# A change to a kernel

A Trainium2 kernel in raw Bass. Each change is traced through the code before it is run; then its result is given, and at the end why.

## The inputs

From the reference program:

~~~python
D_MODEL = 1024
BATCH = 1
SEQ = 256
DEPTH = 2
HEAD_DIM = 64
ROT_DIM = HEAD_DIM // 4
ROPE_THETA = 500000.0
EPS = 1e-6
Q_BLOCK = 128
A_HEADS = 4
IDX_HEADS = 8
IDX_DIM = 64
INDEX_TOPK = 256
B_HEADS = 4
MOBA_BLOCK = 256
MOBA_TOPK = 3
MOBA_Q_CHUNK = 16
C_HEADS = 4
C_VDIM = 2 * HEAD_DIM
D_FF = 2816
WIDTH_A = A_HEADS * HEAD_DIM
WIDTH_B = B_HEADS * HEAD_DIM
WIDTH_C = C_HEADS * C_VDIM
MIX_WIDTH = WIDTH_A + WIDTH_B + WIDTH_C
IN_SPLITS = (A_HEADS * HEAD_DIM, HEAD_DIM, HEAD_DIM, IDX_HEADS * IDX_DIM, IDX_DIM, IDX_HEADS,
             B_HEADS * HEAD_DIM, B_HEADS * HEAD_DIM, B_HEADS * HEAD_DIM,
             C_HEADS * 2 * HEAD_DIM, C_HEADS * 2 * HEAD_DIM, C_HEADS * C_VDIM,
             D_MODEL, D_MODEL, D_MODEL)
IN_WIDTH = sum(IN_SPLITS)
GDN_HEADS = 8
GDN_DK = 128
GDN_DV = 128
GDN_CONV = 4
CHUNK = 64
CNV_CH = 1024
CNV_K = 31
W_Q = GDN_HEADS * GDN_DK
W_K = GDN_HEADS * GDN_DK
W_V = GDN_HEADS * GDN_DV
W_Z = GDN_HEADS * GDN_DV
W_BETA = GDN_HEADS
def setup_inputs(seed=0):
    out = dict(first_inputs(seed))
    for name, value in second_inputs(seed + 1).items():
        if name != "x":
            out[name + "_2"] = value
    return out
def setup_inputs(seed=0):
    import zlib
    import numpy as np
    out = dict(_drawn_inputs(seed))
    spreads = {}
    factors = {'ffn1_norm_pre_2': 3.247,
     'ffn1_norm_post_2': 4.784,
     'mix_norm_post_2': 3.25,
     'gdn_norm_w_2': 11.846,
     'cnv_pw1_b_2': 4.087,
     'cnv_ln_g_2': 9.733,
     'cnv_ln_b_2': 4.214,
     'ffn2_norm_pre_2': 4.865,
     'ffn2_norm_post_2': 20.233,
     'cnv_b_o_2': 7.399}
    for name, (base, spread) in spreads.items():
        noise = np.random.default_rng([zlib.crc32(name.encode()), seed]).standard_normal(out[name].shape)
        drawn = base * np.exp(spread * noise) if base else spread * noise
        out[name] = __import__('jax').numpy.asarray(drawn.astype(out[name].dtype))
    for name, factor in factors.items():
        out[name] = (out[name] * factor).astype(out[name].dtype)
    return out
~~~

## The kernel

This version passes the check below. Parts that the changes do not touch are left out, as marked.

~~~python
import itertools
import math
from contextlib import ExitStack
import numpy as np
import concourse.bass as bass
from concourse import mybir
F32 = mybir.dt.float32
F32R = mybir.dt.float32r
I32 = mybir.dt.int32
ALU = mybir.AluOpType
ACT = mybir.ActivationFunctionType
AX = mybir.AxisListType
# ... lines 13 to 15 left out
S = 256
QT = S // P
LAYERS = 2
# ... lines 19 to 35 left out
PAIRS = ((7, 8), (9, 10))
# ... lines 37 to 39 left out
FFN_TILES = 4 * PLAIN + len(PAIRS) * PAIR_SLOTS + FB
TURN_ORDER = (0, 1, 2, 3, 4, 5, 6, 8, 7, 10, 9)
SUM_OF = {"M1": 0, "M5": 1, "M6": 2, "M3": 4, "M7": 5, "M2": 6, "M4": 8}
SUM_BANKS = {"M1": 6, "M6": 6, "M7": 6, "M4": 6, "M5": 7, "M3": 7, "M2": 5}
RAW_OF = {"M1": "b11", "M5": "t1", "M6": "t2", "M3": "b22", "M7": "t3", "M2": "b21", "M4": "t4"}
BEHIND = ("M6", "M2")
BLOCK = 4 * 512
# ... lines 47 to 61 left out
T1 = 2 * FFN_TILES + 4 * 7 + 2 * 12 + 16
T2 = 2 * FFN_TILES + 2 * 32 + 24
LOADED = []
for mixer in (T1 - 2 * FFN_TILES, T2 - 2 * FFN_TILES):
# ... lines 66 to 89 left out
    def __init__(self, sem, plan, name, env, once=False):
        self.sem, self.names, self.env, self.count, self.once = sem, [], env, 0, once
        self.plan = plan.setdefault(name, [])
    def did(self, event):
        if event not in self.names:
            self.names.append(event)
        assert not self.plan or self.plan[self.count % len(self.plan)] == event, event
        self.count += 1
        return 1
    def at(self, event, lay=None):
        if event not in self.plan:
            self.env.missing.append((self, event))
            return 1
        lay = 0 if self.once else self.env.lay if lay is None else lay
        return lay * len(self.plan) + self.plan.index(event) + 1
# ... lines 105 to 123 left out
def program(nc, a, out, plan):
    env = Env()
    counted = bool(plan)
    env.lay, env.missing = 0, []
    tracks = {}
    with ExitStack() as ctx:
        def sb(name, shape, dt=F32):
            return ctx.enter_context(nc.sbuf_tensor(name, [P] + shape, dt))[:]
        def sem(name):
            return ctx.enter_context(nc.semaphore(name))
# ... lines 134 to 169 left out
        W = sb("W", [WIDE])
# ... lines 171 to 197 left out
        out_done = sem("output_written")
        pro_pe, pro_act, pro_dve, pro_pool = (track("setup_" + e, True) for e in ("products", "scalar", "vector", "pool"))
        names = ("norm", "mix", "soft")
        first = {n: [track(f"first_{n}_{e}") for e in ("products", "scalar", "vector", "pool")] for n in names}
        first["ffn"] = [track(f"first_ffn_{e}") for e in ("products", "scalar", "vector")]
        second = {n: [track(f"second_{n}_{e}") for e in ("products", "scalar", "vector", "pool")] for n in
# ... lines 204 to 209 stand in the diff
            return ap.unsqueeze(2).to_broadcast([ap.shape[0], ap.shape[1], n])
        def bank(b, at=0, to=512):
            return PS[:, b, at:to]
        def stage1(lay, i):
            return 3 * lay + i
        def stage2(lay, i):
            return 3 * LAYERS + 3 * lay + i
# ... lines 217 to 221 left out
        block = ctx.enter_context(nc.Block())
# ... lines 223 to 244 left out
        raw = {n: view(BLOCK) for n in ("b11", "b12", "b21", "b22", "t1", "t2")}
        low_of = {n: lows[:, i * BLOCK:(i + 1) * BLOCK] for i, n in enumerate(raw)}
        raw["t3"], low_of["t3"] = raw["b12"], low_of["b12"]
        raw["t4"], low_of["t4"] = sq.rearrange("p k s -> p (k s)"), low_t4
# ... lines 249 to 252 left out
        tail = slice(2 * PAIRS[1][0] * S, FB * S)
# ... lines 254 to 309 left out
        def blocks_landed(s, p):
            return 32 * (len(PAIRS) * ffn_number(s) + p + 1)
        def load_block(sp, p, name, gate, up):
            ks = slice(4 * (name[1] == "2"), 4 * (name[1] == "2") + 4)
            c = PAIRS[p][name[2] == "2"] * CHUNK
            dst = raw[name].rearrange("p (k n) -> p k n", k=4)
            sp.dma_start(dst[:, :, 0:CHUNK], gate[:, ks, c:c + CHUNK]).then_inc(blocks_in[name], 16)
            sp.dma_start(dst[:, :, CHUNK:2 * CHUNK], up[:, ks, c:c + CHUNK]).then_inc(blocks_in[name], 16)
        def load_ffn(sp, t, ff, tag, lay, gate, up, down, mixer, before, between):
# ... lines 319 to 330 left out
            blocks = (("b11", "M1"), ("b12", "M7"), ("b22", "M3"), ("b21", "M2"))
# ... lines 332 to 353 left out
        def load_step(sp, t, w, name, c, n):
# ... lines 355 to 360 left out
            elif name == "VB":
# ... lines 362 to 367 left out
        @block.sync
        def _(sp):
            load_x(sp, 0)
            before = None
            for lay in range(LAYERS):
                t = Tiles(lay * T1)
                for half in range(2):
# ... lines 375 to 381 left out
                    load_ffn(sp, t, first["ffn"], f"f{half}", lay, kmajor(a["ffn_w_gate"][lay, half]),
                             kmajor(a["ffn_w_up"][lay, half]), a["ffn_w_down"][lay, half],
                             (first["mix"], lay) if half == 1 else None, before, lambda: None)
                    before = (first["ffn"], f"f{half}", lay, 1)
                assert t.k == T1
            for lay in range(LAYERS):
                t = Tiles(lay * T2 + LAYERS * T1)
                for half in range(2):
                    if half == 1:
                        w = kmajor(a["mix_w_in_2"][lay])
                        for n_, (name, c, n) in enumerate(MIX2_TILES):
                            load_step(sp, t, w, name, c, n)
                            if name == "QKV0":
                                load_post(sp, stage2(lay, 1), lay, "mix_norm_post_2")
# ... lines 396 to 398 left out
                    w = kmajor(a[f"ffn{half + 1}_w_in_2"][lay])
                    def between(lay=lay, half=half):
                        load_post(sp, stage2(lay, 2 * half), lay, f"ffn{half + 1}_norm_post_2")
                        if half == 0:
                            load_ba(sp, lay)
                    load_ffn(sp, t, second["ffn"], f"f{half}", lay, w[:, :, 0:DFF], w[:, :, DFF:2 * DFF],
                             a[f"ffn{half + 1}_w_out_2"][lay], (second["mix"], lay) if half == 1 else None, before, between)
                    before = (second["ffn"], f"f{half}", lay, 1)
                assert t.k == T2
# ... lines 408 to 481 left out
        def high(e, t, n=1):
            for _ in range(n):
                e.wait_ge(landed[t.load_slot()], t.landed())
                e.wait_ge(used, t.number() + 1)
                dst, src = part_views(t, wh)
                act_(dst, src, ACT.Copy).then_inc(hi_ready, 1)
                t.k += 1
        def low(e, t, n=1, engine=None):
            for _ in range(n):
                e.wait_ge(hi_ready, t.number() + 1)
                dst, src = part_views(t, wl)
                (engine or v_).tensor_tensor(dst, src, part_views(t, wh)[0], ALU.subtract).then_inc(lo[t.slot()], 1)
                t.k += 1
        def low_ready(pe, t, i=0):
            pe.wait_ge(lo[t.slot(i)], t.turn(i) + 1)
# ... lines 497 to 502 stand in the diff
            return ap.rearrange("p (i n) -> p i n", i=2)
        def high_sum(e, t, ff, s, tag, p, n):
            u = SUM_OF[n]
            sum_ready(e, ff, s, tag, p, n)
            e.wait_ge(used, t.number(u) + 1)
            dst, src = wp[:, :, t.slot(u), :], by_planes(raw[RAW_OF[n]])
# ... lines 509 to 513 left out
        def low_sum(e, t, n, half=None):
            u = SUM_OF[n]
            e.wait_ge(hi_ready, t.number(u + (half if n in BEHIND else 0)) + 1)
            dst, src, highs = by_planes(low_of[RAW_OF[n]]), by_planes(raw[RAW_OF[n]]), wp[:, :, t.slot(u), :]
# ... lines 518 to 548 left out
        act_ = nc.scalar.activation
# ... lines 550 to 582 left out
        def pe_down_tok(pe, t, tiles, lhs, ready, sig, by_half=False, between=lambda: None, inner=lambda: None,
# ... lines 584 to 603 left out
            for q in range(1 if by_half else QT):
                for i in range(AHEAD):
# ... lines 606 to 609 left out
                    elif i == AHEAD - 1:
# ... lines 611 to 639 left out
        def pe_sum_product(pe, t, ff, tag, p, n, part, start):
# ... lines 641 to 644 left out
            for k in range(4):
# ... lines 646 to 648 left out
                if k == 0:
                    one.then_inc(used, 2 if n in ("M3", "M4") else 1)
            ins.then_inc(ff[0].sem, ff[0].did(f"{tag}.{n}.{p}"))
        def pe_ffn(pe, t, ff, s, tag, first_at, by_half=False, between=lambda: None, down_at=None, inner=lambda: None):
# ... lines 653 to 692 left out
            def two_chunks(p):
# ... lines 694 to 701 left out
                product("M3", sum_part(1, 0))
# ... lines 703 to 705 left out
                product("M7", sum_part(0, 1))
# ... lines 707 to 727 left out
            def ready(c):
                for at, (one, other) in zip((0, FRONT), PAIRS):
                    if c == at + 1:
                        turn(other)
                    elif c == at + 2:
# ... lines 733 to 738 left out
        def pe_mix1(pe, t, tr, so, s, lay):
# ... lines 740 to 795 left out
            def after(name, m):
                if (name, m) == ("QI", 2):
                    turn("SA")
                elif (name, m) == ("VB", 2):
                    turn("QI")
                elif (name, m) == ("BB", 0):
                    index(0)
                elif (name, m) == ("QC", 0):
                    index(2)
                elif (name, m) == ("QC", 2):
                    turn("BB")
                elif (name, m) == ("KC", 0):
                    index(4)
                elif (name, m) == ("KC", 2):
                    turn("QC")
            def free(name):
                if name == "QI":
                    pe.wait_ge(tr[1].sem, tr[1].at("cp.VC"))
                elif name == "VB":
                    pe.wait_ge(tr[1].sem, tr[1].at("cp.KI"))
                    pe.wait_ge(tr[2].sem, tr[2].at("y.SA"))
                elif name == "BB":
                    pe.wait_ge(tr[1].sem, tr[1].at("cp.QI"))
                elif name == "QC":
                    pe.wait_ge(tr[1].sem, tr[1].at("cp.VB"))
                elif name == "KC":
# ... lines 822 to 849 left out
            for j in range(len(UNITS) + 2):
# ... lines 851 to 887 left out
                if j >= 2:
# ... lines 889 to 898 left out
                    for m, kb in order:
                        if gr == "A":
                            v, r, blk = va[:, kb, :], slice((m // 2) * HD, (m // 2 + 1) * HD), m % 2
                        elif gr == "B":
# ... lines 903 to 938 left out
        m2 = second["mix"]
        dl = second["delta"]
        cv = second["conv"]
# ... lines 942 to 1014 left out
        def pe_delta(pe, t):
# ... lines 1016 to 1035 left out
            for g in range(2):
                q_, k_, v_h = (lambda h, c, o_=o_: heads[:, o_ + 4 * g + h, c * P:(c + 1) * P] for o_ in (0, 8, 16))
                for c in range(QT):
# ... lines 1039 to 1046 left out
                    elif c == 0:
# ... lines 1048 to 1172 left out
        def pe_setup2(pe, c):
# ... lines 1174 to 1184 left out
            elif c == FRONT - 1:
                pe.wait_ge(pro_act.sem, pro_act.at("cols2.1"))
        @block.tensor
        def _(pe):
            pe.sem_inc(used, AHEAD)
            pe_setup(pe)
            for lay in range(LAYERS):
                env.lay = lay
                t = Tiles(lay * T1)
                s = stage1(lay, 0)
                pe_ffn(pe, t, first["ffn"], s, "f0", 1, inner=lambda: pe_xt(
                    pe, s + 1, 0, sqt, lambda h: pe.wait_ge(xn_made, 4 * env.lay + 1 + h)))
                pe_mix1(pe, t, first["mix"], first["soft"], s + 1, lay)
                pe_ffn(pe, t, first["ffn"], s + 2, "f1", 1, False, lambda: pe_xt_ffn(pe, s + 3, 0),
                       (lambda c: pe_setup2(pe, c)) if lay == LAYERS - 1 else None)
            for lay in range(LAYERS):
                env.lay = lay
                t = Tiles(lay * T2 + LAYERS * T1)
                s = stage2(lay, 0)
                pe_ffn(pe, t, second["ffn"], s, "f0", 2, True)
                pe_xt_mix(pe, s + 1, LAYERS + lay)
                pe_mix2(pe, t, s + 1)
                pe_ffn(pe, t, second["ffn"], s + 2, "f1", 2,
# ... lines 1208 to 1212 left out
        def act_rstd(e, tr, tag, src, scale, eps, n, i=0, ready=None, name=None):
            r_ = rstd[:, i, 0:n]
            act_(r_, src, ACT.Ln, bias=consts[:, eps:eps + 1], scale=scale).then_inc(
                tr[1].sem, tr[1].did(f"{tag}.ln"))
            e.wait_ge(tr[1].sem, tr[1].at(f"{tag}.ln"))
            act_(r_, r_, ACT.Exp, scale=-0.5).then_inc(
# ... lines 1219 to 1223 left out
        def act_xh(e, s, q, ks, gain):
            for k in ks:
                e.wait_ge(xt_done, 8 * s + 4 * q + k // 2 + 1)
                act_(xh[:, k, q * P:(q + 1) * P], xt_bank(s, q, k), ACT.Identity, scale=gain(k)).then_inc(xh_made, 1)
        def act_sum(e, tr, name, col, src, spare, scale):
            act_(spare, src, ACT.Square, scale=scale, accum_out=ss[:, col:col + 1]).then_inc(tr[1].sem, tr[1].did(name))
        def act_root(e, tr, lay, made, tag, col, n=1, bias=None):
# ... lines 1231 to 1234 left out
            if bias is None:
                ins = act_(r_, r_, ACT.Exp, scale=-0.5)
            else:
                ins = act_(r_, r_, ACT.Exp, scale=-0.5, bias=bias)
            ins.then_inc(tr[1].sem, tr[1].did(tag + ".rstd"))
        def act_post(e, tr, lay, tag, q, made, scale=1.0):
# ... lines 1241 to 1243 left out
            act_sum(e, tr, f"{tag}.ss{q}", 2 + q, PS[:, 2 * q:2 * q + 2, :].rearrange("p b n -> p (b n)"),
                    act2.rearrange("p a q c -> p (a q c)"), scale * D ** -0.5)
            act_root(e, tr, lay, f"{tag}.ss{q}", f"{tag}.{q}", 2 + q, 1, consts[:, 2:3])
        def act_post_by_half(e, tr, lay, tag, made):
# ... lines 1248 to 1259 left out
            act_(r_, r_, ACT.Exp, scale=-0.5, bias=consts[:, 2:3]).then_inc(tr[1].sem, tr[1].did(f"{tag}.1.rstd"))
        def act_mix_in(e, t, tr, s, gain, post=None):
# ... lines 1262 to 1276 left out
            else:
# ... lines 1278 to 1285 left out
                for b in (2, 3):
                    act_(tok(sqt, b), tok(x, b), ACT.Copy, scale=rs[:, 1:2]).then_inc(xn_made, 1)
            act_xh(e, s, 1, range(KB), gain)
        def act_ffn(e, t, ff, tr, s, tag, gain, post=None, midway=lambda: None, more=1, chunk=lambda c: None,
# ... lines 1290 to 1328 left out
            def silu_of(c, q, src):
                if c >= 2:
                    e.wait_ge(ff[0].sem, ff[0].at(f"{tag}.ht{c - 2}"))
                act_(act2[:, c % 2, q, :], src, ACT.Silu, scale=rs[:, q:q + 1]).then_inc(ff[1].sem, ff[1].did(f"{tag}.g{c}.{q}"))
            def turned(c):
                e.wait_ge(ff[0].sem, ff[0].at(f"{tag}.ht{c}"))
                act_(hh[:, 2 * c * S:(2 * c + 2) * S], bank(4), ACT.Copy).then_inc(
                    ff[1].sem, ff[1].did(f"{tag}.hh{c}"))
            def kept(dst, n, name, p):
                e.wait_ge(ff[0].sem, ff[0].at(f"{tag}.{n}.{p}"))
                act_(dst, bank(SUM_BANKS[n]), ACT.Copy).then_inc(ff[1].sem, ff[1].did(f"{tag}.{name}.{p}"))
            def sums_high():
# ... lines 1341 to 1346 stand in the diff
                    silu(c - 1)
                kept(m1s, "M1", "m1s", p)
                hi(p, "M3")
                kept(m5s, "M5", "m5s", p)
                hi(p, "M7")
                kept(u2s, "M6", "u2s", p)
# ... lines 1353 to 1377 left out
            for c in range(2, PLAIN - 1):
                silu(c - 1)
                high(e, t, 2)
                turned(c - 1)
                chunk(c)
                if c == 4:
                    sums_high()
# ... lines 1385 to 1390 stand in the diff
            hi(0, "M6")
# ... lines 1392 to 1398 stand in the diff
            hi(1, "M5")
            hi(1, "M6")
            two_chunks(1, *PAIRS[1])
            tables(LN_EXP)
            midway()
            high(e, t, FB - FRONT - 5 + more)
        def act_mix1(e, t, tr, so):
# ... lines 1406 to 1417 left out
            def take(name):
                e.wait_ge(tr[0].sem, tr[0].at("t." + name))
                at = 0
                for to, n, r in HEADS_OUT[name]:
# ... lines 1422 to 1425 left out
                    else:
                        ins = act_(dst, src, ACT.Identity, scale=small[:, 6 * env.lay + r:6 * env.lay + r + 1])
# ... lines 1428 to 1440 left out
            act_(wi, sa[:, :, 448:456], ACT.Copy, scale=float((8 * 64) ** -0.5)).then_inc(tr[1].sem, tr[1].did("cp.WI"))
# ... lines 1442 to 1476 left out
            def gate(parts=2):
# ... lines 1478 to 1481 left out
                act_(hidb(2 * k, 2), bank(2 + k % 2), ACT.Tanh, scale=0.5).then_inc(so[1].sem, so[1].did(f"gate{k}"))
# ... lines 1483 to 1542 left out
        def act_mix2(e, t):
# ... lines 1544 to 1551 left out
            def root(j):
# ... lines 1553 to 1555 left out
                act_(bank(4), bank(4), ACT.Exp, scale=-0.5).then_inc(m2[1].sem, m2[1].did(f"l2.{j}.rstd"))
            def gated(num):
                e.wait_ge(m2[0].sem, m2[0].at(f"p.GLU_G{num}"))
                for b in range(4):
                    if num and b == 0:
                        e.wait_ge(m2[2].sem, m2[2].at(f"glu.{num - 1}.3"))
                    act_(gth[:, b, :], bank(2 + b // 2, b % 2 * S, (b % 2 + 1) * S), ACT.Tanh, scale=0.5,
# ... lines 1563 to 1565 left out
            act_(ab[0:8, 1, :], PS[0:8, 4, 0:S], ACT.Tanh, scale=0.5).then_inc(m2[1].sem, m2[1].did("cp.BETA"))
            high(e, t, 3)
            e.wait_ge(m2[2].sem, m2[2].at("absa"))
            act_(lg[AROWS, 1, :], lg[AROWS, 0, :], ACT.Exp, scale=-1.0).then_inc(m2[1].sem, m2[1].did("sp.e"))
# ... lines 1570 to 1577 left out
            act_(ngtok, bank(4, 0, 16).rearrange("p (t h) -> p t h", t=QT), ACT.Copy, scale=-1.0).then_inc(m2[1].sem, m2[1].did("ngtok"))
# ... lines 1579 to 1604 left out
        def act_delta(e, t, last_silu):
# ... lines 1606 to 1612 left out
            def fill(read_first=False):
# ... lines 1614 to 1617 left out
                if m == 3:
# ... lines 1619 to 1622 left out
                    else:
                        ins = act_(hidb(4 * num, 4), both_banks(0), ACT.Tanh, scale=0.5)
# ... lines 1625 to 1640 left out
            for g in range(2):
# ... lines 1642 to 1683 left out
                if g == 1:
                    e.wait_ge(cv[0].sem, cv[0].at("mean.sum"))
                    act_(bank(6, 0, S), bank(6, 0, S), ACT.Copy, scale=1.0 / D).then_inc(cv[1].sem, cv[1].did("mean"))
# ... lines 1687 to 1690 left out
                act_(q_, q_, ACT.Square, scale=P * EPS ** 0.5).then_inc(dl[1].sem, dl[1].did(f"{g}.qsq"))
# ... lines 1692 to 1703 left out
            def root(i):
                e.wait_ge(dl[0].sem, dl[0].at(f"os{i}"))
                z = bank(NORM_BANKS[i])
                act_(z, z, ACT.Ln, bias=consts[:, 3:4], scale=1.0 / P).then_inc(dl[1].sem, dl[1].did(f"o{i}.ln"))
                e.wait_ge(dl[1].sem, dl[1].at(f"o{i}.ln"))
                act_(z, z, ACT.Exp, scale=-0.5).then_inc(dl[1].sem, dl[1].did(f"o{i}.rstd"))
# ... lines 1710 to 1716 left out
            act_(r_, r_, ACT.Ln, bias=consts[:, 1:2], scale=1.0 / D).then_inc(cv[1].sem, cv[1].did("ln.ln"))
# ... lines 1718 to 1722 left out
            act_(r_, r_, ACT.Exp, scale=-0.5).then_inc(cv[1].sem, cv[1].did("ln.rstd"))
# ... lines 1724 to 1746 left out
            for k in range(KB):
                bo = env.g2[:, k, B_O:B_O + 1]
                act_(sq[:, k, :], hidb(KB + k), ACT.Identity, scale=bo, bias=bo).then_inc(m2[1].sem, m2[1].did(f"bo{k}"))
# ... lines 1750 to 1757 left out
        @block.scalar
        def _(e):
# ... lines 1760 to 1783 left out
            for lay in range(LAYERS):
                env.lay = lay
                t = Tiles(lay * T1, t.k - T1 if lay else 0, PART_WIDTHS)
                tr = first["norm"]
                s = stage1(lay, 0)
                g1 = cols1[:, :, 3 * lay:3 * lay + 3]
                act_ffn(e, t, first["ffn"], tr, s, "f0", lambda k: g1[:, k, 0:1], None, decays if lay == 0 else lambda: None,
                        1, angles if lay == 0 else lambda c: None)
                act_mix_in(e, t, tr, s + 1, lambda k: g1[:, k, 1:2])
                act_mix1(e, t, first["mix"], first["soft"])
                act_ffn(e, t, first["ffn"], tr, s + 2, "f1", lambda k: g1[:, k, 2:3], None,
                        middle=cols2_made if lay == LAYERS - 1 else lambda: None)
                assert t.k == T1 + 1
            e.wait_ge(pro_act.sem, pro_act.at("cols2.1"))
            post = None
            for lay in range(LAYERS):
# ... lines 1800 to 1802 left out
                t = Tiles(lay * T2 + LAYERS * T1, 1)
                tr, ff, mx = second["norm"], second["ffn"], second["mix"]
                s = stage2(lay, 0)
                def post_of(tag, track_, made, scale=1.0, by_half=False, lay=lay):
                    at = lambda b: (track_.sem, track_.at(f"{made}.{b}", lay))
                    return lambda q: (act_post_by_half(e, second["norm"], lay, tag, at) if by_half and q else
                                      act_post(e, second["norm"], lay, tag, q, at, scale))
                act_ffn(e, t, ff, tr, s, "f0", lambda k: g2[:, k, G_F1:G_F1 + 1], post, act_ba)
                if lay == 0:
                    e.wait_ge(pro_dve.sem, pro_dve.at(f"half{LAYERS - 1}"))
                act_mix_in(e, t, tr, s + 1, lambda k: g2[:, k, G_MX:G_MX + 1], post_of("pf0", ff[0], "f0.dn", by_half=True))
                act_mix2(e, t)
                act_ffn(e, t, ff, tr, s + 2, "f1", lambda k: g2[:, k, G_F2:G_F2 + 1], post_of("pmix", mx[0], "out", 0.5),
                        more=0 if lay == LAYERS - 1 else 1)
                post = post_of("pf1", ff[0], "f1.dn")
# ... lines 1818 to 1841 left out
        def dve_post(e, tr, tag, loaded, lay, by_half=False):
# ... lines 1843 to 1849 left out
            def added(q):
                e.wait_ge(tr[1].sem, tr[1].at(f"{tag}.{q}.rstd", lay))
                for b in (2 * q, 2 * q + 1):
                    e.wait_ge(tr[2].sem, tr[2].at(f"{tag}.s{b}", lay))
                    v_.scalar_tensor_tensor(tok(x, b), bank(b), rs[:, 2 + q:3 + q], tok(x, b), ALU.mult,
                                            ALU.add).then_inc(x_upd, 1)
            return gained, added
        def dve_residual(e, track_, made, lay):
            def added(q):
                for b in (2 * q, 2 * q + 1):
                    e.wait_ge(track_.sem, track_.at(f"{made}.{b}", lay))
                    v_.scalar_tensor_tensor(tok(x, b), bank(b), 0.5, tok(x, b), ALU.mult, ALU.add).then_inc(x_upd, 1)
# ... lines 1862 to 1882 left out
        def dve_ffn(e, t, ff, tr, s, tag, gain, update=None, midway=lambda: None, chunk=lambda c: None):
# ... lines 1884 to 1922 left out
            def own(name):
                e.wait_ge(ff[2].sem, ff[2].at(f"{tag}.{name}"))
            q0, q1, front, back = slice(0, P), slice(P, S), slice(0, 4), slice(4, KB)
            def sums0():
                e.wait_ge(tr[1].sem, tr[1].at(f"{tag}.ss1"))
                v_.tensor_tensor(sq, xh, xl, ALU.add).then_inc(ff[2].sem, ff[2].did(f"{tag}.S0"))
            def sums1():
                own("S0")
                v_.tensor_tensor(sq[:, back, q1], sq[:, front, q1], sq[:, back, q1], ALU.add).then_inc(
                    ff[2].sem, ff[2].did(f"{tag}.S1"))
            def sums3():
                own("S1")
                v_.tensor_tensor(sq[:, front, q1], sq[:, front, q0], sq[:, front, q1], ALU.subtract).then_inc(
                    ff[2].sem, ff[2].did(f"{tag}.S3"))
            def sums2():
                own("S3")
                v_.tensor_tensor(sq[:, front, q0], sq[:, back, q1], sq[:, front, q0], ALU.subtract).then_inc(
                    ff[2].sem, ff[2].did(f"{tag}.S2"))
            def sums4():
                own("S2")
# ... lines 1943 to 1948 left out
            def block(p, n, a_, b_):
                v_.tensor_tensor(raw[n], raw[a_], raw[b_], ALU.subtract).then_inc(
                    ff[2].sem, ff[2].did(f"{tag}.{n.upper()}.{p}"))
            def block1(p):
                e.wait_ge(blocks_in["b11"], blocks_landed(s, p))
                e.wait_ge(blocks_in["b12"], blocks_landed(s, p))
                block(p, "t1", "b12", "b11")
            def block2(p):
# ... lines 1957 to 1965 stand in the diff
                    own("sl1")
                else:
                    e.wait_ge(ff[0].sem, ff[0].at(f"{tag}.M4.{p - 1}"))
# ... lines 1969 to 1974 stand in the diff
            def summed(p, dst, a_, b_, product, copy, name):
                e.wait_ge(ff[0].sem, ff[0].at(f"{tag}.{product}.{p}"))
                e.wait_ge(ff[1].sem, ff[1].at(f"{tag}.{copy}.{p}"))
                v_.tensor_tensor(dst, a_, b_, ALU.add).then_inc(ff[2].sem, ff[2].did(f"{tag}.{name}.{p}"))
            def two_chunks(p, c, d):
# ... lines 1980 to 1989 stand in the diff
                    turned(c - 1)
                summed(p, bank(7), bank(7), u2s, "M3", "u2s", "c12")
                low_whole(p, "M4", "T4")
                summed(p, m5s, bank(6), m5s, "M7", "m5s", "c22")
                t.k += PAIR_SLOTS
                gated_of(d, 0, bank(7, CHUNK, 2 * CHUNK))
                low(e, t, 1)
                own(f"c22.{p}")
# ... lines 1998 to 2000 left out
                own(f"c11.{p}")
# ... lines 2002 to 2021 left out
            low_whole(0, "M1", "T1")
            turned(PLAIN - 2)
            low_whole(0, "M5", "T2")
            block4(0)
            two_chunks(0, *PAIRS[0])
            for c in range(PLAIN - 1, CHUNKS + 1):
                chunk(c)
            low(e, t, 1)
            block1(1)
# ... lines 2031 to 2037 stand in the diff
            low_whole(1, "M1", "T1")
            low_whole(1, "M5", "T2")
            two_chunks(1, *PAIRS[1])
            midway()
            low(e, t, FB - FRONT - 5)
        def dve_index(e, tr, j):
# ... lines 2044 to 2046 left out
            for i, h in enumerate(hs):
# ... lines 2048 to 2051 left out
                else:
                    ins = v_.scalar_tensor_tensor(isc[q], src, wi[:, q, h:h + 1], isc[q], ALU.mult, ALU.add)
                step(e, tr, ins, name)
            if j in (1, 5):
                v_.tensor_tensor(isc[q], isc[q], cmask[:, S - nk:S], ALU.add).then_inc(tr[2].sem, tr[2].did(f"isc{q}"))
                hold(e, "vector", tr[2].sem, tr[2].at(f"isc{q}"))
        def dve_topk(e, tr, q, r):
# ... lines 2059 to 2065 left out
            if r == TOPK // 8 - 1:
# ... lines 2067 to 2069 left out
                step(e, tr, v_.tensor_tensor(ibias[q], ibias[q], cmask[:, S - nk:S], ALU.add), f"ibias{q}")
        def dve_mix1(e, tr, so, lay):
            def squares(name):
                n, c = NORMED[name], TURNED.index(name) % 2
                e.wait_ge(tr[1].sem, tr[1].at("sq." + name))
                v_.tensor_reduce(head_ss[:, c, 0:QT * n // HD], sqh(c, n).rearrange("p t (h d) -> p (t h) d", d=HD), AX.X,
                                 ALU.add).then_inc(tr[2].sem, tr[2].did("ss." + name))
# ... lines 2077 to 2110 left out
            def rotated(name):
# ... lines 2112 to 2116 left out
                for h0, h1 in ((0, 5), (6, 7)) if name == "SA" else ((0, 8),):
                    z = y[:, :, h0:h1, 0:16]
                    ins = v_.tensor_tensor(z, z, by_sin[:, :, h0:h1, :], ALU.add)
# ... lines 2120 to 2141 left out
            for j, (gr, q) in enumerate(UNITS):
# ... lines 2143 to 2146 left out
                for c in range(2):
                    src = bank((6 if j == 0 else 4) + c, 0, 2 * nk).rearrange("p (i n) -> p i n", i=2)
                    ins = v_.scalar_tensor_tensor(z[:, 2 * c:2 * c + 2, :], src, HD ** -0.5, bc(mask, 2), ALU.mult, ALU.add)
# ... lines 2150 to 2156 left out
                elif j < 6:
# ... lines 2158 to 2181 left out
            for b in range(4):
                e.wait_ge(tr[0].sem, tr[0].at(f"yb.{b}"))
                v_.scalar_tensor_tensor(blk2(merged, b), hidb(8 + 2 * b, 2), 1.0, bank(4 + b), ALU.add, ALU.mult).then_inc(
                    tr[2].sem, tr[2].did(f"mb{b}"))
            dve_parts(e, so, ol, oT1, oh, "oh", "ol", (2, 3))
            def gate(n, h0, b0, b):
                e.wait_ge(tr[0].sem, tr[0].at(f"y{n}.{b}"))
                step(e, tr, v_.scalar_tensor_tensor(bank(b0 + b), hidb(h0 + 2 * b, 2), 1.0, bank(b0 + b), ALU.add, ALU.mult),
                     f"g{n}{b}")
            for b in range(4):
                gate("a", 0, 0, b)
                v_.tensor_tensor(blk2(merged, b), blk2(merged, b), bank(b), ALU.add).then_inc(tr[2].sem, tr[2].did(f"ma{b}"))
            for b in range(4):
# ... lines 2195 to 2198 left out
                v_.tensor_tensor(bank(4 + b), bank(4 + b), blk2(merged, b), ALU.add).then_inc(tr[2].sem, tr[2].did(f"mc{b}"))
# ... lines 2200 to 2213 left out
        def dve_angles(e, c):
# ... lines 2215 to 2220 left out
            if c == 3:
# ... lines 2222 to 2225 left out
                step(e, pr, v_.tensor_scalar(red, ang, 1.0 / TWO_PI, magic, ALU.mult, ALU.add), "turns0")
                step(e, pr, v_.tensor_scalar(red, red, magic, None, ALU.subtract), "turns")
            elif c == 4:
                for i, part in enumerate((c1, c2, c3)):
                    step(e, pr, v_.scalar_tensor_tensor(ang, red, -part, ang, ALU.mult, ALU.add), f"red{i}")
            elif c == 5:
                step(e, pr, v_.tensor_scalar(red, ang, lim, -lim, ALU.min, ALU.max), "redsin")
                step(e, pr, v_.scalar_tensor_tensor(ang, red, -1.0, red, ALU.mult, ALU.max), "absang")
                step(e, pr, v_.tensor_scalar(red2, ang, -1.0, math.pi / 2, ALU.mult, ALU.add), "angles")
            elif c == 6:
# ... lines 2236 to 2238 left out
                v_.tensor_reduce(lsum.rearrange("p (l a) -> p l a", l=LAYERS), lp, AX.X, ALU.add).then_inc(
                    pro_dve.sem, pro_dve.did("lsum"))
        def dve_lambda(e):
# ... lines 2242 to 2244 left out
            for l in range(LAYERS):
                step(e, pr, v_.tensor_tensor(lam[:, l:l + 1], l2[:, l, 0:1], l2[:, l, 1:2], ALU.subtract), f"lam{l}")
                step(e, pr, v_.tensor_scalar(lam[:, l:l + 1], lam[:, l:l + 1], lam_init[l], None, ALU.add), f"lami{l}")
# ... lines 2248 to 2262 left out
        def dve_conv(e, n0, n1):
            for n in range(n0, min(n1, 2 * TAPS * 4)):
# ... lines 2265 to 2269 left out
                if tap == 0:
# ... lines 2271 to 2273 left out
                    ins = v_.tensor_scalar(part, src, w, env.g2[:, b, W_B:W_B + 1], ALU.mult, ALU.add)
                else:
                    e.wait_ge(cv[2].sem, cv[2].at(f"cv.{hf}.{tap - 1}.{b4}"))
                    ins = v_.scalar_tensor_tensor(conv[:, b, :] if tap == TAPS - 1 else part, src, w, part, ALU.mult, ALU.add)
# ... lines 2278 to 2284 left out
        def dve_mix2(e, lay):
# ... lines 2286 to 2290 left out
            def gated(num):
                e.wait_ge(m2[1].sem, m2[1].at(f"gth.{num}.3"))
                step(e, m2, v_.tensor_scalar(gth, gth, 1.0, 0.5, ALU.add, ALU.mult), f"sg{num}")
                e.wait_ge(m2[0].sem, m2[0].at(f"p.GLU_A{num}"))
                for b in range(4):
                    did(v_.scalar_tensor_tensor(glu[:, 4 * num + b, TAPS - 1:], bank(b // 2, b % 2 * S, (b % 2 + 1) * S),
                                                env.g2[:, 4 * num + b, B_A:B_A + 1], gth[:, b, :], ALU.add,
                                                ALU.mult), f"glu.{num}.{b}")
            def short(n, b0s=(0, 2)):
                e.wait_ge(m2[1].sem, m2[1].at(f"cp.QKV{n}"))
                for b0 in b0s:
                    for tap in range(CTAPS):
                        for b in (b0, b0 + 1):
# ... lines 2304 to 2311 left out
                            else:
                                e.wait_ge(m2[2].sem, m2[2].at(f"q.{n}.{tap - 1}.{b}"))
                                ins = v_.scalar_tensor_tensor(heads[:, 4 * n + b, :] if tap == CTAPS - 1 else part, src, w,
                                                              part, ALU.mult, ALU.add)
# ... lines 2316 to 2323 left out
            step(e, m2, v_.tensor_scalar(ab[AROWS, 0, :], PS[AROWS, 4, 0:S], gd[AROWS, 1, lay:lay + 1], None, ALU.add), "cp.A")
            did(v_.scalar_tensor_tensor(lg[AROWS, 0, :], ab[AROWS, 0, :], -1.0, ab[AROWS, 0, :], ALU.mult, ALU.max), "absa")
            e.wait_ge(m2[1].sem, m2[1].at("cp.BETA"))
            did(v_.tensor_scalar(ab[0:8, 1, :], ab[0:8, 1, :], 1.0, 0.5, ALU.add, ALU.mult), "beta")
            e.wait_ge(m2[1].sem, m2[1].at("sp.ln"))
            step(e, m2, v_.scalar_tensor_tensor(lg[AROWS, 2, :], ab[AROWS, 0, :], 0.0, lg[AROWS, 1, :], ALU.max, ALU.add), "softplus")
            step(e, m2, v_.tensor_scalar(lg[AROWS, 2, :], lg[AROWS, 2, :], gd[AROWS, 0, lay:lay + 1], None, ALU.mult), "decay")
            for c in range(QT):
                did(v_.tensor_tensor_scan(lg[AROWS, 3, c * P:(c + 1) * P], ones[AROWS, :], lg[AROWS, 2, c * P:(c + 1) * P],
                                          0.0, ALU.mult, ALU.add), f"gsum{c}")
# ... lines 2334 to 2339 left out
            for n in range(6):
# ... lines 2341 to 2348 left out
                elif 1 <= n <= 2:
                    taps(5)
                elif n == 0:
# ... lines 2352 to 2388 left out
            for b in range(4):
# ... lines 2390 to 2392 left out
                step(e, m2, v_.scalar_tensor_tensor(bank(b), hidb(2 * b, 2), 1.0, bank(b), ALU.add, ALU.mult), f"ga{b}")
                e.wait_ge(m2[1].sem, m2[1].at(f"bo{2 * b + 1}"))
                did(v_.tensor_tensor(blk2(merged, b), bank(b), sqp(b), ALU.add), f"ma{b}")
            for b in range(4):
                e.wait_ge(m2[0].sem, m2[0].at(f"yb.{b}"))
                step(e, m2, v_.scalar_tensor_tensor(bank(4 + b), hidb(KB + 2 * b, 2), 1.0, bank(4 + b), ALU.add, ALU.mult), f"gb{b}")
# ... lines 2399 to 2401 left out
                did(v_.tensor_tensor(bank(4 + b), bank(4 + b), blk2(merged, b), ALU.add), f"mb{b}")
            low_merged(e, m2, 3)
        def dve_delta(e, taps):
# ... lines 2405 to 2409 left out
            def both_squares(i):
                e.wait_ge(dl[1].sem, dl[1].at(f"osq{i}"))
                did(tt(sqp(i), sqp(i), blk2(heads, i), ALU.add), f"oq{i}")
            for g in range(2):
                hs = slice(4 * g, 4 * g + 4)
                for c in range(QT):
                    wp(f"{g}.gb.{c}")
                    did(tt(DU["gbm", c], four(2 + 2 * c), bc(tmask, 4), ALU.add), f"{g}.gbm.{c}")
# ... lines 2418 to 2450 left out
                for l in range(1, 7):
                    if (g, l) == (1, 6):
                        for i in range(4):
                            e.wait_ge(cv[2].sem, cv[2].at(f"cv.0.{TAPS - 1}.{i}"))
                        v_.tensor_tensor(lnsq[2], blk2(conv, 0), blk2(conv, 1), ALU.add).then_inc(cv[2].sem, cv[2].did("mean.0"))
                        e.wait_ge(cv[2].sem, cv[2].at("mean.0"))
                        v_.tensor_tensor(lnsq[2][:, 0:S], lnsq[2][:, 0:S], lnsq[2][:, S:2 * S], ALU.add).then_inc(
# ... lines 2458 to 2472 left out
                else:
                    e.wait_ge(cv[2].sem, cv[2].at(f"cv.1.{TAPS - 1}.3"))
                    v_.tensor_tensor(lnsq[3], blk2(conv, 2), blk2(conv, 3), ALU.add).then_inc(cv[2].sem, cv[2].did("mean.all"))
# ... lines 2476 to 2484 left out
            for i in (0, 2):
                e.wait_ge(cv[1].sem, cv[1].at(f"ln.sq{i + 1}"))
                v_.tensor_tensor(lnsq[i], lnsq[i], lnsq[i + 1], ALU.add).then_inc(cv[2].sem, cv[2].did(f"sq.{i}"))
            e.wait_ge(cv[2].sem, cv[2].at("sq.2"))
            v_.tensor_tensor(lnsq[0], lnsq[0], lnsq[2], ALU.add).then_inc(cv[2].sem, cv[2].did("sq.all"))
            for i in (2, 3):
                both_squares(i)
        @block.vector
        def _(e):
# ... lines 2494 to 2501 left out
            for lay in range(LAYERS):
                env.lay = lay
                tr, ff, mx = first["norm"], first["ffn"], first["mix"]
                g1 = cols1[:, :, 3 * lay:3 * lay + 3]
                env.subln = small[:, 6 * LAYERS + lay:6 * LAYERS + lay + 1]
                s = stage1(lay, 0)
                t = Tiles(lay * T1, 2 if lay else 0)
                dve_ffn(e, t, ff, tr, s, "f0", lambda k: g1[:, k, 0:1], update,
                        (lambda: dve_lambda(e)) if lay == 0 else lambda: None,
                        (lambda c: dve_angles(e, c)) if lay == 0 else lambda c: None)
                dve_mix_in(e, tr, s + 1, lambda k: g1[:, k, 1:2], dve_residual(e, ff[0], "f0.dn", lay))
                dve_mix1(e, mx, first["soft"], lay)
                t.k = T1 - FFN_TILES + 2
                dve_ffn(e, t, ff, tr, s + 2, "f1", lambda k: g1[:, k, 2:3], dve_residual(e, mx[0], "out", lay),
                        halves if lay == LAYERS - 1 else lambda: None)
                update = dve_residual(e, ff[0], "f1.dn", lay)
            for lay in range(LAYERS):
                env.lay = lay
                tr, ff, mx = second["norm"], second["ffn"], second["mix"]
# ... lines 2521 to 2523 left out
                s = stage2(lay, 0)
                t = Tiles(lay * T2 + LAYERS * T1, 4 if lay else 2)
                dve_ffn(e, t, ff, tr, s, "f0", lambda k: g2[:, k, G_F1:G_F1 + 1], update, dve_ba)
# ... lines 2527 to 2529 left out
                dve_mix2(e, lay)
                t.k = T2 - FFN_TILES + 4
                dve_ffn(e, t, ff, tr, s + 2, "f1", lambda k: g2[:, k, G_F2:G_F2 + 1],
                        dve_post(e, tr, "pmix", lay * 48 + 32, lay))
                update = dve_post(e, tr, "pf1", lay * 48 + 48, lay)
            for q in range(QT):
# ... lines 2536 to 2543 stand in the diff
                for c in range(QT):
                    if l == 0:
                        e.wait_ge(dl[2].sem, dl[2].at(f"{g}.at.{c}"))
                    elif l == 1:
                        e.wait_ge(dl[2].sem, dl[2].at(f"{g}.U0.{c}"))
# ... lines 2549 to 2552 left out
            for g in range(2):
                low(e, t, 4 - 2 * g, nc.gpsimd)
                masked(g, 0)
                low(e, t, 1, nc.gpsimd)
                masked(g, 1)
                low(e, t, 1, nc.gpsimd)
                for l in range(2, 6):
                    masked(g, l)
                    if l <= 4 - g:
# ... lines 2562 to 2567 stand in the diff
            T = pro_pool
            n = [0]
            def ok(ins, name=None):
                name = name or f"s{n[0]}"
                n[0] += 1
                ins.then_inc(T.sem, T.did(name))
# ... lines 2574 to 2578 left out
            fill(ident[:], [[-1, P]], 0, 1, ALU.not_equal, 1.0, "ident")
            ok(p_.memset(ones[:], 1.0), "ones")
            ok(p_.memset(cmask[:], 0.0))
            fill(cmask[:, P:S], [[-1, P]], 0, 1, ALU.is_ge, NEG, "cmask")
            for lay in range(LAYERS):
                env.lay = lay
# ... lines 2585 to 2592 stand in the diff
            fill(tmask[:], [[1, P]], 0, -1, ALU.is_ge, NEG)
            ok(p_.memset(levels[:], 0.0))
            for l in range(6):
                w = 1 << l
                v = levels[:, l, :].rearrange("p (i y) -> p i y", y=2 * w)[:, :, w:2 * w]
                ok(p_.memset(v, 1.0))
                fill(v, [[-2 * w, P // (2 * w)], [0, w]], 0, 1, ALU.is_ge, 0.0)
                fill(v, [[2 * w, P // (2 * w)], [0, w]], w - 1, -1, ALU.is_ge, 0.0)
# ... lines 2601 to 2606 stand in the diff
            for lay in range(LAYERS):
                env.lay = lay
                pool_mix2(e, Tiles(lay * T2 + LAYERS * T1))
            env.lay = 0
    assert not (counted and env.missing), env.missing[0][1]
    return {n: t.names for n, t in tracks.items()}
# ... lines 2613 to 2627 left out
~~~

## The check

Each version is built for the chip and then run in the instruction-level simulator with its race detector on. The run must end, and the outputs must be finite and agree with the reference within bounds. A version can fail by a data race, a semaphore race, a deadlock, NaN or inf, wrong values, a read of memory that it has not written, or a refusal by the build. The simulator fills memory that was never written with NaN and refuses most reads of bytes that still belong to an earlier tile.

## Change 1, to the kernel above

~~~diff
--- before.py
+++ after.py
@@ -204,6 +204,7 @@
                   ("norm", "mix", "delta", "conv")}
         second["ffn"] = [track(f"second_ffn_{e}") for e in ("products", "scalar", "vector")]
         blocks_in = {n: sem(f"weight_block_loaded_{n}") for n in ("b11", "b12", "b21", "b22")}
+        third_sum_in = sem("third_block_sum_made")
         def bc(ap, n):
             return ap.unsqueeze(1).to_broadcast([ap.shape[0], n, ap.shape[1]])
         def bcl(ap, n):
@@ -497,6 +498,8 @@
         def sum_ready(e, ff, s, tag, p, n):
             if n in ("M1", "M3", "M2"):
                 e.wait_ge(blocks_in[RAW_OF[n]], blocks_landed(s, p))
+            elif n == "M7":
+                e.wait_ge(third_sum_in, blocks_landed(s, p) // 2)
             else:
                 e.wait_ge(ff[2].sem, ff[2].at(f"{tag}.{RAW_OF[n].upper()}.{p}"))
         def by_planes(ap):
@@ -1341,6 +1344,9 @@
                 e.wait_ge(ff[2].sem, ff[2].at(f"{tag}.S4"))
                 for i in range(2):
                     act_(sums_h[i], sq[:, 4 * i:4 * i + 4, :], ACT.Copy).then_inc(ff[1].sem, ff[1].did(f"{tag}.sh{i}"))
+            def negated(p):
+                e.wait_ge(ff[2].sem, ff[2].at(f"{tag}.T1.{p}"))
+                act_(raw["b12"], raw["b12"], ACT.Copy, scale=-1.0).then_inc(ff[1].sem, ff[1].did(f"{tag}.b12n.{p}"))
             hi = lambda p, n: high_sum(e, t, ff, s, tag, p, n)
             def two_chunks(p, c, d):
                 if p == 0:
@@ -1385,6 +1391,7 @@
                 high(e, t, 2)
             silu(PLAIN - 2)
             high(e, t, 1)
+            negated(0)
             hi(0, "M1")
             turned(PLAIN - 2)
             hi(0, "M5")
@@ -1392,7 +1399,9 @@
             two_chunks(0, *PAIRS[0])
             for c in range(PLAIN - 1, CHUNKS + 1):
                 chunk(c)
-            high(e, t, 4)
+            high(e, t, 3)
+            negated(1)
+            high(e, t, 1)
             middle()
             high(e, t, FRONT - 5 - 4)
             hi(1, "M1")
@@ -1957,9 +1966,6 @@
                 e.wait_ge(blocks_in["b22"], blocks_landed(s, p))
                 own(f"T1.{p}")
                 block(p, "t2", "b22", "t1")
-            def block3(p):
-                own(f"T2.{p}")
-                block(p, "t3", "b22", "b12")
             def block4(p):
                 e.wait_ge(blocks_in["b21"], blocks_landed(s, p))
                 if p == 0:
@@ -1969,6 +1975,8 @@
                 block(p, "t4", "b21", "t2")
             def low_whole(p, n, unread):
                 own(f"{unread}.{p}")
+                if n == "M3":
+                    e.wait_ge(third_sum_in, blocks_landed(s, p) // 2)
                 low_sum(e, t, n).then_inc(lo[t.slot(SUM_OF[n])], 1)
             def low_behind(n, half):
                 low_sum(e, t, n, half).then_inc(lo[t.slot(SUM_OF[n] + half)], 1)
@@ -1980,10 +1988,9 @@
                 low_behind("M6", 0)
                 low_behind("M6", 1)
                 if p == 0:
-                    block3(p)
                     gated(c - 1)
-                low_whole(p, "M3", "T3")
-                low_whole(p, "M7", "T3")
+                low_whole(p, "M3", "T2")
+                low_whole(p, "M7", "T1")
                 low_behind("M2", 0)
                 low_behind("M2", 1)
                 if p == 0:
@@ -2031,7 +2038,6 @@
             low(e, t, 2)
             block2(1)
             low(e, t, 1)
-            block3(1)
             low(e, t, 2)
             block4(1)
             low(e, t, 3)
@@ -2536,8 +2542,15 @@
                 update[0](q)
                 update[1](q)
             env.lay = 0
+        def pool_sum(e, ff, s, tag, p):
+            e.wait_ge(ff[1].sem, ff[1].at(f"{tag}.b12n.{p}"))
+            e.wait_ge(blocks_in["b22"], blocks_landed(s, p))
+            e.dma_start(raw["t3"], raw["b22"], accum_op=ALU.add).then_inc(third_sum_in, 16)
         def pool_mix2(e, t):
+            ff = second["ffn"]
             low(e, t, 4 if env.lay else 2, nc.gpsimd)
+            for p in range(len(PAIRS)):
+                pool_sum(e, ff, stage2(env.lay, 0), "f0", p)
             t.k = FFN_TILES
             low(e, t, 16 + 24 + AHEAD, nc.gpsimd)
             def masked(g, l):
@@ -2562,6 +2575,8 @@
                         low(e, t, 1, nc.gpsimd)
                 low(e, t, 3 if g == 0 else 6, nc.gpsimd)
             low(e, t, 3 * KB - AHEAD + 4, nc.gpsimd)
+            for p in range(len(PAIRS)):
+                pool_sum(e, ff, stage2(env.lay, 2), "f1", p)
         @block.gpsimd
         def _(e):
             p_ = nc.gpsimd
@@ -2585,8 +2600,14 @@
                 t = Tiles(lay * T1, 0, PART_WIDTHS)
                 if lay:
                     low(e, t, 2, nc.gpsimd)
+                ff = first["ffn"]
+                for p in range(len(PAIRS)):
+                    pool_sum(e, ff, stage1(lay, 0), "f0", p)
                 t.k = FFN_TILES
                 low(e, t, T1 - 2 * FFN_TILES + 2, nc.gpsimd)
+                if lay < LAYERS - 1:
+                    for p in range(len(PAIRS)):
+                        pool_sum(e, ff, stage1(lay, 2), "f1", p)
             e.wait_ge(first["mix"][2].sem, first["mix"][2].at("mc3"))
             load_params2(e)
             ok(p_.memset(tmask[:], 0.0))
@@ -2601,6 +2622,8 @@
             ok(p_.tensor_copy(levels[half[1], 0:6, 0:HD], levels[half[1], 0:6, half[1]]))
             for r in half:
                 ok(p_.tensor_copy(identc[r], ident[r, r]))
+            for p in range(len(PAIRS)):
+                pool_sum(e, ff, stage1(LAYERS - 1, 2), "f1", p)
             e.wait_ge(pro_pe.sem, pro_pe.at("cols2.0"))
             for c in range(QT):
                 ok(p_.memset(DU["U", c][half[1], :, half[0]], 0.0), "masks" if c == 1 else None)
~~~

### Trace

1. The hunks, in the diff's order.
   - New semaphore `third_sum_in`.
   - `sum_ready`: the M7 case now waits on it.
   - New `negated(p)` on ScalarE rewrites `raw["b12"]` in place and signals `b12n.p`.
   - Call `negated(0)` goes before `hi(0, "M1")`.
   - Call `negated(1)` goes between `high(e, t, 3)` and `high(e, t, 1)`.
   - `block3` is removed, with its event `T3`.
   - `low_whole` for M3 gains a wait on `third_sum_in`.
   - M3 and M7 now name T2 and T1 as their `unread` events, and both `block3` calls go.
   - New `pool_sum` is an accumulating DMA of b22 into t3, called from `pool_mix2` (f0, f1) and from the first-stage Pool code (f0, f1, and the last f1 after the setup copies).

2. Is the value right? `raw["t3"], low_of["t3"] = raw["b12"], low_of["b12"]`, so t3 is the b12 bytes. The old code formed b22 - b12 there. The new one writes -b12, then adds b22. Negation is exact and the add rounds once, so the result is the same number. Both operands are 4 * 512 = 2048 elements per partition, with no cast visible between the two views.

3. Is the DMA legal? The Trainium skill's DMA page ties per-element accumulate to SWDGE, issued from GpSimd. `e` is the gpsimd engine and both sides are SBUF. Rows are contiguous, so no element is named twice. The same page warns that an accumulate reads its destination and writes it later, so every other access to b12 needs a semaphore; steps 4 to 6 look for each.

4. Accesses to b12 before the DMA. SP loads b12 with two +16 increments. `block1(p)` waits for `blocks_landed` on b11 and b12, then reads b12 to make T1. `negated` waits for T1.p, so it follows both the load and the read. `pool_sum` waits for `b12n.p`, the completion of the ScalarE write. T1 is the only remaining reader of the original b12: T2 is b22 - t1 and T4 is b21 - t2. The chain load, T1, negate, DMA is complete.

5. Accesses after the DMA. ScalarE's `hi(p, "M7")` calls `sum_ready`, which waits for `third_sum_in` at the full count. VectorE's `low_whole(p, "M3", ...)` waits on that same value and precedes `low_whole(p, "M7", "T1")` on the same engine; the latter also waits on `hi_ready` of M7. Could SP reload b12 for the next pair too early? The table `("b12", "M7")` pairs the reload with product M7. The exact wait is in lines left out, but the table is unchanged, and M7 needs both parts that follow the DMA.

6. The source b22 needs the same question. `pool_sum` waits for `blocks_in["b22"]`. The reload is paired with M3, whose high part may run before the DMA ends, since `sum_ready` for M3 asks only for the block. The low part of M3 waits for `third_sum_in`, though, and the product needs the low part. The new line `if n == "M3"` closes this.

7. Semaphore arithmetic. `blocks_landed` is 32 * (2 * ffn_number + p + 1); half is 16 per DMA. First FFN: p=0 waits 16, p=1 waits 32. FFN 3: 112 and 128. Last FFN, number 7: 240 and 256. One DMA is issued per pair. Pool's order is first-stage lay 0 f0, f1; lay 1 f0, f1; then second-stage lay 0 f0, f1; lay 1 f0, f1, matching execution. Two in-flight DMAs sharing a semaphore, under a wait for the count of only one of them, would be a fault by the DMA page. Here p=1 needs `b12n.1`, which needs the b12 reload after M7.0, which needs the count 16 first. Only one is ever in flight.

8. Event lookup. `at` uses `env.lay`. The first-stage loop sets it, and after the loop it remains LAYERS - 1 for the late f1 calls; `ff` still names `first["ffn"]`. `pool_mix2` runs with `env.lay = lay` and `ff = second["ffn"]`. `b12n` is issued once per tag and pair, so the plan stays periodic. T3's visible consumers, M7's `sum_ready` and two `low_whole` calls, all moved.

9. Can `negated(0)` block ScalarE for ever? T1.0 on VectorE precedes `low_whole(0, "M1", "T1")`, the first low that needs the M1 high. Turning PLAIN - 2 also comes after that low. The exact place of `block1(0)` is left out, but the plain highs and `silu(PLAIN - 2)` are already issued. No visible work before T1.0 needs a later ScalarE instruction.

10. Can `negated(1)` block? VectorE does `low(e, t, 1)`, then `block1(1)`. ScalarE has supplied three highs by then, so one low can run. b12 for p=1 depends on M7.0, finished before the front down products. VectorE already stopped at one low for that load, so ScalarE stopping at three does not create a smaller supply. T1.1 then releases it.

11. Pool order. Each f0 call sits after the FFN head lows (0 or 2 tiles, 2 or 4 in the second stage) and before the mixer lows; neither pair sum needs the mixer. Each ordinary f1 call sits after the two or four head lows of that FFN, which its products need anyway. The loop ends with `pool_sum` before the next layer's head lows, whose highs come later.

12. The last first-stage f1 is the tightest place. Pool waits `mc3`, loads parameters, fills masks, then sums p=0 and p=1, then waits `cols2.0`. `mc3` belongs to the finished mixer. Does a PE wait for `cols2.1` at c = FRONT - 1 close a cycle? That event comes from `middle()`, after `negated(1)`; T1.1 needs M7.0, already past. Pool issues `load_params2` before either sum. The body of `load_params2` is left out; no printed wait closes a cycle.

13. No certain fault remains. The riskiest access is the DMA's read of b22 against the SP reload, closed by the `third_sum_in` wait before M3's low part. The forecast is a pass, with residual risk in the builder's handling of the accumulating DMA and in the hidden Pool waits.

Verdict before the run: it passes the check (chance of passing: 80 in 100).

### Result

The version failed with a data race.

~~~text
RaceCondition: Single-core race (core 0)
READ(W) without proper synchronization with prior op WRITE(W) which is DVE instruction #127, but this READ is only synchronized with DVE instructions through #126.
Prior Instruction I-25501 : DVE TensorTensor wait:S[first_ffn_vector]>=41 out=[dt.float32@W_set+10240:[[14852, 128], [1, 2048]]] in=[dt.float32@W_set+6144:[[14852, 128], [1, 2048]], dt.float32@W_set+8192:[[14852, 128], [1, 2048]]] op=AluOpType.subtract  update:S[first_ffn_vector]++1
Current Instruction I-25510 : DVE TensorTensor wait:S[first_ffn_products]>=28 out=[dt.float32@sq_set:[[2048, 128], [1, 2048]]] in=[dt.float32@W_set+4096:[[14852, 128], [1, 2048]], dt.float32@W_set+10240:[[14852, 128], [1, 2048]]] op=AluOpType.subtract  update:S[first_ffn_vector]++1
~~~

## Trying a fix

The message names two VectorE subtractions. The prior one writes W_set+10240 from +6144 and +8192: `block(p, "t2", "b22", "t1")`. The current one writes sq_set and reads +10240: `block(p, "t4", "b21", "t2")`; its wait on `first_ffn_products` marks p=1, since only the else branch waits for `M4.{p - 1}`. Pair 0 is safe: `low_whole(0, "M5", "T2")` precedes `block4(0)`. For pair 1, `block4(1)` comes before that call, and the order came only from `own(f"T2.{p}")` in `block3(1)`. Deleting `block3(1)` removed it, so VectorE is known complete through #126 while T2.1 is #127. A repair can supply the T2 wait before T4. Inside `block4` it stands with the read and serves every FFN and both pairs.

~~~diff
--- before.py
+++ after.py
@@ -1968,4 +1968,5 @@
                 block(p, "t2", "b22", "t1")
             def block4(p):
+                own(f"T2.{p}")
                 e.wait_ge(blocks_in["b21"], blocks_landed(s, p))
                 if p == 0:
~~~

The wait for T2.p now precedes T4 in all eight FFNs. T2.p is issued earlier on the same engine, so the wait cannot deadlock, and it adds no event or count. The remaining uses of T2 and T3 that are printed keep their order. The residual risk is a fault hidden behind this one: a later layer's accumulating DMA, the last first-stage sum on Pool, or a left-out SP reload wait. Chance of passing: 85 in 100.

The patched version passed the check.

The run confirms that the T2 wait in `block4` closes the race and that no second fault hid behind it in the check; the patched version was not run on a chip. The patch cures the fault and keeps the negation and the accumulating DMA. For pair 0 the wait adds nothing, since `low_whole(0, "M5", "T2")` already supplies it; before the call `block4(1)` it would serve as well.

## Why change 1 failed

The rule that decides: the Trainium skill's VectorE page says that the DRAIN between two VectorE instructions does not make a same-engine read after write safe, and the race detector accepts the read only behind a wait that covers the writer or an explicit drain.

The same page measures that one intervening DVE op removes the stale read, and three lows stand between `block2(1)` and `block4(1)`, so a chip would likely read correctly.

The trace in hindsight. Step 1 recorded that `block3` was removed, and step 8 followed its event `T3` to its visible consumers, but no step listed the wait `own(f"T2.{p}")` that left with it. Step 4 even wrote "T4 is b21 - t2", so the reader of t2 was in view, and did not ask what orders that read after `block2`. Printed code would have settled it: the calls from `block2(1)` to `block4(1)`, and the visible waits of `block4`, which name b21, "sl1" and M4.

Step 13 therefore called no certain fault where a wait was missing from the program itself, and named b22 as the riskiest access. The counts of step 7 recompute correctly. The patched version passes with the b22 read as step 6 left it.

To carry over. When an instruction is removed from an engine or moved to another, list each wait that leaves with it and find the later instructions on the old engine that relied on it. Do so for every index separately, since another wait may come early enough for one pair and too late for the next.
